# A change to a kernel

A Trainium2 kernel in raw Bass. Each change is traced through the code before it is run; then its result is given, and at the end why.

## The inputs

From the reference program:

~~~python
D_MODEL = 1024
BATCH = 1
SEQ = 256
DEPTH = 2
DEC_BATCH = 1
DEC_SEQ = 256
PAST_LEN = 128
GRID_W = 64
Q_BLOCK = 128
HEAD_DIM = 64
EPS = 1e-6
A_HEADS = 8
A_KV_HEADS = 2
A_GROUP = A_HEADS // A_KV_HEADS
A_WIDTH = A_HEADS * HEAD_DIM
A_KV_WIDTH = A_KV_HEADS * HEAD_DIM
ROT_FREQS = HEAD_DIM // 4
ROPE_THETA = 10000.0
B_HEADS = 4
B_V_DIM = 2 * HEAD_DIM
B_QK_WIDTH = B_HEADS * 2 * HEAD_DIM
B_WIDTH = B_HEADS * B_V_DIM
N_BRANCHES = 2
IN_COLS = A_WIDTH + 2 * A_KV_WIDTH + 2 * B_QK_WIDTH + B_WIDTH + N_BRANCHES * D_MODEL
REL_BUCKETS = 32
REL_MAX_DIST = 128
N_EXPERTS = 16
N_GROUPS = 4
EXPERTS_PER_GROUP = N_EXPERTS // N_GROUPS
TOP_K = 2
D_FF_EXPERT = 512
kernel_name = 'hybrid_gqa_diffattn_grouped_moe_encoder'
_drawn_inputs = setup_inputs
def setup_inputs(seed: int = 0) -> dict:
    key = jax.random.key(seed)
    ks = jax.random.split(key, 32)
    f32 = jnp.float32
    def nrm(k, shape, scale):
        return jax.random.normal(k, shape, f32) * scale
    return {
        'x_prompt': nrm(ks[0], (BATCH, SEQ, D_MODEL), 1.0),
        'x_sample': nrm(ks[1], (DEC_BATCH, DEC_SEQ, D_MODEL), 1.0),
        'c_prompt': nrm(ks[2], (BATCH, D_MODEL), 1.0),
        'c_sample': nrm(ks[3], (DEC_BATCH, D_MODEL), 1.0),
        'w_ada': nrm(ks[4], (DEPTH, D_MODEL, 6 * D_MODEL), 0.5 * D_MODEL ** -0.5),
        'b_ada': nrm(ks[5], (DEPTH, 6 * D_MODEL), 0.02),
        'norm_attn': 1.0 + nrm(ks[6], (DEPTH, D_MODEL), 0.02),
        'norm_ffn': 1.0 + nrm(ks[7], (DEPTH, D_MODEL), 0.02),
        'w_in': nrm(ks[8], (DEPTH, D_MODEL, IN_COLS), D_MODEL ** -0.5),
        'q_norm_a': 1.0 + nrm(ks[9], (DEPTH, HEAD_DIM), 0.02),
        'k_norm_a': 1.0 + nrm(ks[10], (DEPTH, HEAD_DIM), 0.02),
        'lambda_q1': nrm(ks[11], (DEPTH, HEAD_DIM), 0.1),
        'lambda_k1': nrm(ks[12], (DEPTH, HEAD_DIM), 0.1),
        'lambda_q2': nrm(ks[13], (DEPTH, HEAD_DIM), 0.1),
        'lambda_k2': nrm(ks[14], (DEPTH, HEAD_DIM), 0.1),
        'subln_b': 1.0 + nrm(ks[15], (DEPTH, B_V_DIM), 0.02),
        'rel_bias': nrm(ks[16], (REL_BUCKETS, B_HEADS), 0.5),
        'w_branch_a': nrm(ks[17], (DEPTH, A_WIDTH, D_MODEL), A_WIDTH ** -0.5),
        'w_branch_b': nrm(ks[18], (DEPTH, B_WIDTH, D_MODEL), B_WIDTH ** -0.5),
        'w_out': nrm(ks[19], (DEPTH, D_MODEL, D_MODEL), D_MODEL ** -0.5),
        'w_router': nrm(ks[20], (D_MODEL, N_EXPERTS), D_MODEL ** -0.5),
        'router_bias': nrm(ks[21], (N_EXPERTS,), 0.01),
        'w_gate': nrm(ks[22], (DEPTH, N_EXPERTS, D_MODEL, D_FF_EXPERT), D_MODEL ** -0.5),
        'w_up': nrm(ks[23], (DEPTH, N_EXPERTS, D_MODEL, D_FF_EXPERT), D_MODEL ** -0.5),
        'w_down': nrm(ks[24], (DEPTH, N_EXPERTS, D_FF_EXPERT, D_MODEL), D_FF_EXPERT ** -0.5),
        'final_norm': 1.0 + nrm(ks[25], (D_MODEL,), 0.02),
    }
def setup_inputs(seed=0):
    import zlib
    import numpy as np
    out = dict(_drawn_inputs(seed))
    spreads = {}
    factors = {'norm_attn': 3.598,
     'q_norm_a': 8.0,
     'k_norm_a': 5.418,
     'lambda_q1': 3.363,
     'lambda_k1': 3.605,
     'lambda_q2': 3.302,
     'lambda_k2': 3.561,
     'subln_b': 3.761,
     'final_norm': 2.797}
    for name, (base, spread) in spreads.items():
        noise = np.random.default_rng([zlib.crc32(name.encode()), seed]).standard_normal(out[name].shape)
        drawn = base * np.exp(spread * noise) if base else spread * noise
        out[name] = __import__('jax').numpy.asarray(drawn.astype(out[name].dtype))
    for name, factor in factors.items():
        out[name] = (out[name] * factor).astype(out[name].dtype)
    return out
~~~

## The kernel

This version passes the check below. Parts that the changes do not touch are left out, as marked.

~~~python
import math
from contextlib import ExitStack
import numpy as np
import concourse.bass as bass
from concourse import mybir
F32 = mybir.dt.float32
F32R = mybir.dt.float32r
I32 = mybir.dt.int32
ALU = mybir.AluOpType
ACT = mybir.ActivationFunctionType
AX = mybir.AxisListType.X
P = 128
D = 1024
KC = D // P
SEQ = 256
GROUPS = 2
TOK = SEQ * GROUPS
TT = TOK // P
DEPTH = 2
HD = 64
# ... lines 21 to 26 left out
NE = 16
# ... lines 28 to 34 left out
MAX_TILES = 2 * TOK // P + NE
TILE_ROWS = MAX_TILES * P
BUCKETS = 32
BIG = 1e30
CONST_COLS = {}
_at = 0
for _name, _n in (("ident", P), ("ones", P), ("bd64", P), ("rot", P), ("tri", P), ("cos", SEQ), ("sin", SEQ),
                  ("lower", EPG * EPG), ("tile_no", MAX_TILES), ("tile_at", MAX_TILES + 1), ("place", P),
                  ("expert_at", NE), ("later_at", NE), ("first_of", MAX_TILES),
                  ("tok_no", 2 * TOK // P), ("by_expert", NE), ("bucket", 512)):
    CONST_COLS[_name] = (_at, _n)
    _at += _n
CONST_W = _at
KEPT_W = CONST_COLS["bucket"][0]
RING = 6
ADA = MC * P // 512
# ... lines 51 to 63 left out
PARTS_BEFORE = 16
# ... lines 65 to 90 left out
def constants():
# ... lines 92 to 109 left out
    axis = np.where((i % HD) // 32 == 0, 0, 1)
# ... lines 111 to 118 left out
    bucket = np.where(rel > 0, 16, 0) + np.where(n < 8, n, np.minimum(large, 15))
# ... lines 120 to 134 left out
PERIODS = len(PAIRS)
# ... lines 136 to 263 left out
def build_trunk(nc, t_in, y_prompt, y_sample):
    layer_uses_of = [psum_uses(layer_uses(layer)) for layer in range(DEPTH)]
    layer_count = layer_uses_of[DEPTH - 1][1]
# ... lines 267 to 269 left out
    with ctx:
        def sb(name, shape, dt=F32):
            return ctx.enter_context(nc.sbuf_tensor(name, shape, dt))
        def sem(name):
# ... lines 274 to 279 stand in the diff
            hT = under.enter_context(nc.sbuf_tensor("hT", [P, KC, TOK], F32))
        w_lo = [sb(f"w_lo{s}", [P, 4096], F32R) for s in range(4)]
        w_hi = sb("w_hi", [P, W_BUFS, KC, P], F32R)
        x_hi = sb("x_hi", [P, KC, TOK], F32R)
        x_lo = sb("x_lo", [P, KC, TOK], F32R)
        xT = sb("xT", [P, KC, TOK])
        bias = sb("bias", [P, B_HEADS, 2, SEQ])
        rel_rows = bias[:, :, :, :].rearrange("p h t s -> p h (t s)")
        const = sb("const", [P, KEPT_W])
        with ExitStack() as under:
            zone = under.enter_context(nc.sbuf_tensor("zone", [P, 13 * 1024], F32))
# ... lines 291 to 293 left out
        def part(at, n):
            return z[:, at:at + n]
# ... lines 296 to 311 left out
        o_hi = {"ga": [part_r(11264 + 512 * c, TOK) for c in range(4)],
                "gb": [part_r((8192, 8704, 10240, 10752)[c], TOK) for c in range(4)]}
        o_lo = {"ga": [part_r(512 * c, TOK) for c in range(4)], "gb": [part_r(2048 + 512 * c, TOK) for c in range(4)]}
# ... lines 315 to 317 left out
        xg_lo = part_r(8192, 2048).rearrange("p (b c n) -> p b c n", b=2, c=KC)
        y_row = part(10240, 2048).rearrange("p (b d) -> p b d", b=2)
        aT_hi = part_r(12288, 512).rearrange("p (f n) -> p f n", f=FC)
# ... lines 321 to 326 stand in the diff
        relb = part(9216, 4)
        relb_wide = part(9220, 512).rearrange("p (h q) -> p h q", h=B_HEADS)
        bucket = part(9732, 512)
        x_square = part(12288, 1024)
        x_diag = part(11264, TOK).rearrange("p (t n) -> p t n", t=TT)
        x_rms = part(11776, 2 * TT).rearrange("p (i t) -> p i t", i=2)
        gate_rows = ring[1][:, 0:GROUPS * D].rearrange("p (g d) -> p g d", g=GROUPS)
        norm_row = ring[1][:, GROUPS * D:(GROUPS + 1) * D]
        gate_diag = ring[2][:, 0:GROUPS * D].rearrange("p (g c n) -> p g c n", g=GROUPS, c=KC)
        x_squares = ring[2][:, GROUPS * D:(GROUPS + 1) * D]
        with ExitStack() as under:
            tmp = under.enter_context(nc.sbuf_tensor("tmp", [P, 2, TOK], F32))
        br_hi = sb("br_hi", [P, 2, 4, P], F32R)
        root = sb("root", [P, 2, TOK])
        squares = root[:, :, SEQ:TOK]
        silu = tmp
        act_rows = root[:, 0, :]
        rstd = sb("rstd", [P, TOK])
        ka_turned = rstd
        params = sb("params", [P, DEPTH, PAR_W])
# ... lines 347 to 354 left out
        lam_s = part(10264, 6 * DEPTH).rearrange("p (i v l) -> p i v l", i=3, v=2)
# ... lines 356 to 362 left out
        ob_rms = sb("ob_rms", [P, 2, 2 * PERIODS])
# ... lines 364 to 368 left out
        logits = part(12288, TOK)
        tok_root2 = part(12800, TT)
        tok_rstd2 = part(12808, TT)
        spread_diag = part(8192, TOK).rearrange("p (t n) -> p t n", t=TT)
        beats = part(11392, 512).rearrange("p (i q a b) -> p i q a b", i=2, a=EPG, b=EPG)
        picked = part(11904, (TT + 1) * NE)
        rank = part(11984, (TT + 1) * NE)
# ... lines 376 to 381 stand in the diff
        reached = part(9216, 200).rearrange("p (m i) -> p m i", m=2 * TT)
        in_tile = part(9416, 192).rearrange("p (m i) -> p m i", m=2 * TT)
        at_place = part(4096, 1024).rearrange("p (m r) -> p m r", m=2 * TT)
        row_f = part(9608, 3 * MAX_TILES).rearrange("p (w i) -> p w i", w=3)
        row_i = sb("row_i", [P, 2, MAX_TILES], I32)
        row_now = sb("row_now", [P, 2, 2], I32)
        four = sb("four", [P, 4, TT])
        ends = sb("ends", [P, 2, 8 + NE])
        by_tile = zone[0:1, 10976:10976 + MAX_TILES * NE].rearrange("p (i e) -> p i e", i=MAX_TILES)
        plan_f = sb("plan_f", [1, 4 + MAX_TILES])
        plan_i = sb("plan_i", [1, 4 + MAX_TILES], I32)
# ... lines 393 to 398 left out
        def K(name, rows=P):
            at, n = CONST_COLS[name]
            return const[0:rows, at:at + n]
        names = ["mod_ready", "ada_rows", "x_hi_ready", "x_lo_ready", "w_hi_ready", "w_lo_ready",
                 "vaT_ready", "sq_ready", "sumsq_ready", "xn_ready", "h_ready_a", "h_ready_v", "qkb_ready",
                 "v_ready", "rope_in", "rope_done",                  "oa_ready", "ob_root", "got_weighed", "mix_ready", "ob_ready", "gate_ready", "m_ready", "br_hi_ready", "br_lo_ready",
# ... lines 405 to 409 left out
        S = {n: sem(n) for n in names}
# ... lines 411 to 415 left out
        w_landed = [[sem(f"w_landed{par}{k}") for k in range(3)] for par in range(2)]
        xg_landed = [sem(f"xg_landed{par}") for par in range(2)]
# ... lines 418 to 423 stand in the diff
        sp_passed = sem("sp_passed")
        passed = sem("passed")
# ... lines 426 to 430 left out
        part_used = sem("part_used")
# ... lines 432 to 436 left out
        y_ready = sem("y_ready")
        y_sent = [sem(f"y_sent{par}") for par in range(2)]
        y_stored = [sem(f"y_stored{par}") for par in range(2)]
# ... lines 440 to 443 left out
        in_rel = sem("in_rel")
# ... lines 445 to 470 left out
            def step(self, ins):
                ins.then_inc(self.handle, 1)
                self.n += 1
            def last(self):
                self.eng.wait_ge(self.handle, self.n)
# ... lines 476 to 483 left out
        def pairs_of(eng):
            eng.wait_ge(S["plan_ready"], 1)
            before = eng.value_load(plan_i[0:1, 0:1], min_val=0, max_val=(DEPTH - 1) * MAX_TILES // 2)
            rest = eng.value_load(plan_i[0:1, 2:3], min_val=NE // 2 - 1, max_val=MAX_TILES // 2 - 1)
# ... lines 488 to 499 left out
        def wait_h(eng, c):
            if c in SHIFT_ACT:
                eng.wait_ge(S["h_ready_a"], KC - len(SCALE_DVE) + SHIFT_ACT.index(c) + 1)
            else:
                eng.wait_ge(S["h_ready_v"], [k for k in range(KC) if k not in SHIFT_ACT].index(c) + 1)
        @block.sync
        def _(sp):
            def load(layer, b):
                dst = ring[SLOT[b]][:, :]
                if b.startswith("ada"):
                    src = t_in["w_ada"][layer:layer + 1, :, int(b[3:]) * 512:(int(b[3:]) + 1) * 512]\
                        .rearrange("o (p k) n -> p (o k) n", k=KC)
                    dst = dst.rearrange("p (k n) -> p k n", k=KC)
                elif b in W_IN:
                    at, n = W_IN[b]
                    src = t_in["w_in"][layer:layer + 1, :, at:at + n].rearrange("o (k p) n -> p (o k) n", p=P)
                    dst = dst[:, 0:KC * n].rearrange("p (k n) -> p k n", k=KC)
                elif b == "bra":
                    src = t_in["w_branch_a"][layer:layer + 1, :, :].rearrange("o (k p) n -> p (o k) n", p=P)
                    dst = dst.rearrange("p (k n) -> p k n", k=A_GROUP)
                elif b == "brb":
                    src = t_in["w_branch_b"][layer:layer + 1, :, :].rearrange("o (k p) n -> p (o k) n", p=P)
                    dst = dst.rearrange("p (k n) -> p k n", k=B_HEADS)
                else:
                    half = int(b[2:])
                    src = t_in["w_out"][layer:layer + 1, :, half * 512:(half + 1) * 512]\
# ... lines 526 to 534 stand in the diff
                                 y_dram.rearrange("(j t p) d -> p j t d", j=2, p=P)[:, :, t, :])\
                      .then_inc(got_rows[t], 16)
            for t in range(TT):
                x_in = t_in[("x_prompt", "x_sample")[t // 2]]
                sp.dma_start(got[0][:, t, :], x_in[0, (t % 2) * P:(t % 2 + 1) * P, :]).then_inc(in_x[t], 16)
            for layer in range(DEPTH):
                sp.wait_ge(planned, layer + 1)
                nc.sync.sem_inc(sp_passed, 1)
                before = sp.value_load(plan_i[0:1, 1:2], min_val=0, max_val=DEPTH * MAX_TILES // 2)
                for b in BLOCKS:
                    if not TURN[b]:
                        par = 0 if SLOT[b] in EXPERT_SLOTS[0] else 1
                        left = LAST_PARTS[par][EXPERT_SLOTS[par].index(SLOT[b])]
                        sp.wait_ge(part_used, before * 12 + PARTS_BEFORE - left)
# ... lines 549 to 554 stand in the diff
                for k, (name, s) in enumerate(zip(("w_gate", "w_up", "w_down"), EXPERT_SLOTS[0])):
                    sp.wait_ge(used[s], layer * SLOT_BLOCKS[s] + SLOT_BLOCKS[s])
                    sp.dma_start(ring[s][:, :].rearrange("p (k n) -> p k n", k=(KC, KC, FC)[k]),
                                 t_in[name][layer:layer + 1, 0, :, :].rearrange("o (k p) n -> p (o k) n", p=P))\
                      .then_inc(w_landed[0][k], 16)
                def load_weights(k, e, par):
                    name = ("w_gate", "w_up", "w_down")[k]
                    sp.dma_start(ring[EXPERT_SLOTS[par][k]][:, :].rearrange("p (k n) -> p k n", k=(KC, KC, FC)[k]),
                                 t_in[name][layer:layer + 1, e, :, :]
# ... lines 564 to 566 left out
                sp.wait_ge(used[s], layer * SLOT_BLOCKS[s] + SLOT_BLOCKS[s])
                load_weights(0, slice(1, 2), 1)
                load_weights(1, slice(1, 2), 1)
                sp.wait_ge(planned, layer + 2)
                nc.sync.sem_inc(sp_passed, 1)
                done_before = sp.value_load(plan_i[0:1, 0:1], min_val=0, max_val=(DEPTH - 1) * MAX_TILES // 2)
                rest = sp.value_load(plan_i[0:1, 2:3], min_val=NE // 2 - 1, max_val=MAX_TILES // 2 - 1)
                def expert_of(tile):
                    return sp.value_load(plan_i[0:1, bass.ds(tile + 4, 1)], min_val=0, max_val=NE - 1)
                sp.wait_ge(part_used, PARTS_BEFORE + done_before * 12 + 2)
                load_weights(2, slice(1, 2), 1)
                def expert(p, par):
                    at = (done_before + p) * 12 + 2 + 6 * par
                    e = expert_of(p * 2 + par + 2)
                    for k, after in enumerate((0, 2, 6)):
                        sp.wait_ge(part_used, PARTS_BEFORE + at + after)
                        load_weights(k, bass.ds(e, 1), par)
                with sp.Fori(0, rest) as p:
                    for par in range(2):
                        expert(p, par)
            sp.wait_ge(planned, DEPTH + 1)
            pairs = sp.value_load(plan_i[0:1, 1:2], min_val=0, max_val=DEPTH * MAX_TILES // 2)
            sp.wait_ge(part_used, pairs * 12 + PARTS_BEFORE - 12)
# ... lines 590 to 595 stand in the diff
                sp.dma_start(out[0, (t % 2) * P:(t % 2 + 1) * P, :], got[0][:, t, :]).then_inc(stored, 16)
            sp.wait_ge(stored, 16 * TT)
        @block.tensor
        def _(pe):
# ... lines 600 to 659 left out
            nc.tensor.sem_inc(part_used, PARTS_BEFORE)
# ... lines 661 to 698 left out
            for layer in range(DEPTH):
# ... lines 700 to 759 left out
                pe.wait_ge(S["v_ready"], 1)
# ... lines 761 to 772 left out
                def scores_b(k):
                    c, g = B_UNITS[k]
                    if k == 0:
                        pe.wait_ge(S["qkb_ready"], 8)
                        pe.wait_ge(S["v_ready"], 5)
# ... lines 778 to 926 left out
                def gate_or_up(k_, par, q, at, buffers=part_hi):
# ... lines 928 to 937 left out
                    ins.then_inc(part_used, 1)
                def down(par, q, at):
# ... lines 940 to 950 left out
                    ins.then_inc(part_used, 1)
# ... lines 952 to 957 left out
                def expert(p, par, last=False):
# ... lines 959 to 976 left out
                    pe.wait_ge(y_ready, n + 1)
                    down(par, (buf[d], 0), at + d)
                    down(par, (buf[d + 1], 1), at + d + 1)
                before, rest = pairs_of(pe)
# ... lines 981 to 1000 left out
            pe.wait_ge(y_ready, (before + rest) * 2 + 3)
# ... lines 1002 to 1007 left out
            for t in range(TT):
                pe.wait_ge(gated, t + 1)
                for half in range(2):
                    done(final_use, ("x_tok", t, half),
                         mm(bank[X_BANKS[t][half]][:, :], K("ident"), got[0][:, t, half * 512:(half + 1) * 512],
                            start=False, stop=True))
        @block.scalar
        def _(act):
            af = nc.scalar.activation
            act.dma_start(const[:, :], t_in["const"][:, 0:KEPT_W]).then_inc(in_const, 16)
            act.dma_start(cg[:, 0, :], t_in["c_prompt"].rearrange("o (p k) -> p (o k)", k=KC)).then_inc(in_c, 16)
            act.dma_start(cg[:, 1, :], t_in["c_sample"].rearrange("o (p k) -> p (o k)", k=KC)).then_inc(in_c, 16)
            act.dma_start(rows_in[0:96, 0, :], t_in["b_ada"].rearrange("l (m d) -> (l m) d", d=P)).then_inc(in_rows, 16)
            at = 0
            for name, n in (("norm_attn", 16), ("norm_ffn", 16)):
                act.dma_start(rows_in[at:at + n, 1, :], t_in[name].rearrange("l (c d) -> (l c) d", d=P))\
                    .then_inc(in_rows, 16)
                at += n
            act.dma_start(rows_in[32:34, 1, :], t_in["subln_b"]).then_inc(in_rows, 16)
            for at, name in ((34, "q_norm_a"), (36, "k_norm_a")):
                act.dma_start(rows_in[at:at + 2, 1, :].rearrange("l (two d) -> l two d", two=2),
                              t_in[name].rearrange("l (o d) -> l o d", o=1).to_broadcast([DEPTH, 2, HD]))\
                    .then_inc(in_rows, 16)
            act.dma_start(bucket[0:BUCKETS, :], t_in["const"][0:BUCKETS, KEPT_W:CONST_W]).then_inc(in_rel, 16)
            act.dma_start(relb[0:BUCKETS, :], t_in["rel_bias"]).then_inc(in_rel, 16)
            nc.scalar.sem_inc(silu_ready, 1)
            nc.scalar.sem_inc(y_ready, 1)
            for par in range(2):
                nc.scalar.sem_inc(y_stored[par], 16)
            for t in range(TT):
                act.wait_ge(in_x[t], 16)
                af(x_square, got[0][:, t, :], ACT.Square, accum_out=x_rms[:, 0, t:t + 1]).then_inc(x_mean, 1)
# ... lines 1040 to 1043 left out
            af(x_rms[:, 1, :], x_rms[:, 0, :], ACT.Sqrt, bias=eps[:, 0:1], scale=1.0 / D).then_inc(x_mean, 1)
# ... lines 1045 to 1066 left out
            def high_part(layer, n):
# ... lines 1068 to 1070 left out
                if c == 0 or n == QKV_GROUPS - 4:
                    wait_landed(act, layer, b)
                    nc.scalar.sem_inc(passed, 1)
# ... lines 1074 to 1079 left out
            def norm_split(layer):
                for what in SPLIT_ORDER:
# ... lines 1082 to 1094 left out
                    if c not in SCALE_DVE:
                        ins.then_inc(S["h_ready_a"], 1)
                        act.wait_ge(S["h_ready_a"], [k for k in range(KC) if k not in SCALE_DVE].index(c) + 1)
# ... lines 1098 to 1114 left out
            for layer in range(DEPTH):
                layer_use = layer_uses_of[layer][0]
                if layer:
                    nc.scalar.drain().then_inc(arrived, 1)
                    act.wait_ge(go, layer)
                    nc.scalar.sem_inc(passed, 1)
# ... lines 1121 to 1180 left out
                def branch_high(n):
# ... lines 1182 to 1184 left out
                    if j == 0:
                        wait_landed(act, layer, "br" + gate[1])
                        nc.scalar.sem_inc(passed, 1)
# ... lines 1188 to 1211 left out
                def values_b_out(k, own):
                    c, g = B_UNITS[k]
                    ps = wait_full(act, use, ("values_b", k))
                    for t in range(2):
                        af(squares[:, t, 0:P], ps[:, t * P:(t + 1) * P], ACT.Square, scale=inv_b[:, k % 2, 0, t:t + 1],
                           accum_out=ob_rms[:, 0, 2 * k + t:2 * k + t + 1]).then_inc(S["act_own"], 1)
# ... lines 1218 to 1305 left out
                def high(k, p, par, h, buf, at):
                    act.wait_ge(part_used, PARTS_BEFORE + at + 1 - len(part_hi))
# ... lines 1308 to 1320 left out
                def expert_begin(p, par, last=False):
# ... lines 1322 to 1325 left out
                    act.wait_ge(part_used, PARTS_BEFORE + at)
# ... lines 1327 to 1332 left out
                def expert_end(p, par, last=False):
# ... lines 1334 to 1342 left out
                    act.wait_ge(part_used, PARTS_BEFORE + at + (4 if ends_here else 6))
                    act.wait_ge(y_stored[par], (before + p) * 16 + 16)
                    for half in range(2):
                        ins = nc.scalar.copy(y_row[:, par, half * 512:(half + 1) * 512], bank[2 + half][:, :])
                    ins.then_inc(y_ready, 1)
# ... lines 1348 to 1356 left out
                nc.scalar.sem_inc(passed, 1)
                high(0, 0, 1, 0, 2, before * 12 + 4)
                expert_begin(0, 0)
                before, rest = pairs_of(act)
# ... lines 1361 to 1369 left out
                expert_end(rest, 1, last=True)
# ... lines 1371 to 1378 left out
            def tok_rms(t):
                for half in range(2):
                    ps = wait_full(act, final_use, ("x_tok", t, half))
                    af(x_squares[:, half * 512:(half + 1) * 512], ps[:, :], ACT.Square,
                       accum_out=four[:, half, t:t + 1]).then_inc(tok_squares, 1)
                act.wait_ge(tok_squares, 3 * t + 2)
                af(four[:, 2, t:t + 1], four[:, 0, t:t + 1], ACT.Identity, bias=eps[:, 0:1], scale=1.0 / D)\
                    .then_inc(tok_squares, 1)
                act.wait_ge(tok_squares, 3 * t + 3)
                af(four[:, 3, t:t + 1], four[:, 1, t:t + 1], ACT.Sqrt, bias=four[:, 2, t:t + 1], scale=1.0 / D)\
                    .then_inc(tok_root, 1)
            for t in range(TT):
                act.wait_ge(got_rows[t], DEPTH * 16)
                af(got[0][:, t, :], got[0][:, t, :], ACT.Identity, scale=gw[:, 0, t:t + 1])\
                    .then_inc(S["got_weighed"], 1)
                if t >= 2:
                    tok_rms(t - 2)
            for t in range(TT - 2, TT):
                tok_rms(t)
        @block.vector
        def _(dve):
            v = nc.vector
            own0 = Own(dve, zeroed)
# ... lines 1402 to 1409 left out
            def bias_table():
                dve.wait_ge(in_rel, 16 * 2)
                v.tensor_copy(relb_wide[0:BUCKETS, :, :],
                              relb[0:BUCKETS, :].unsqueeze(2).to_broadcast([BUCKETS, B_HEADS, P])).then_inc(set_bias, 1)
            def lam_products():
# ... lines 1415 to 1418 left out
                v.tensor_reduce(lam_s[:, 0, :, :], lam_pr, AX, ALU.add).then_inc(set_dve, 1)
# ... lines 1420 to 1458 left out
            def low_part(n):
                b, c = W_GROUPS[n]
                dve.wait_ge(S["w_hi_ready"], n + 1)
                v.tensor_tensor(group_view(w_lo[SLOT[b]], b, c), group_view(ring[SLOT[b]], b, c),
                                w_hi[:, n % W_BUFS, :, :].bitcast(F32), ALU.subtract).then_inc(S["w_lo_ready"], 1)
            def norm_scale(c):
                if c not in SCALE_DVE:
                    v.tensor_tensor(hT[:, c, :], xT[:, c, :], rstd[:, :], ALU.mult).then_inc(S["xn_ready"], 1)
# ... lines 1467 to 1504 left out
            def ada_finish(own, which, m0, m1):
                bada = cur[:, PAR["b_ada"] + m0:PAR["b_ada"] + m1]
                own.step(v.tensor_tensor(mod[:, m0:m1, :], mod[:, m0:m1, :],
                                         bada.unsqueeze(2).to_broadcast([P, m1 - m0, GROUPS]), ALU.add))
# ... lines 1509 to 1511 left out
                own.step(v.scalar_tensor_tensor(mul1[:, which, :, :], mod[:, sc_:sc_ + KC, :], 1.0,
                                                cur[:, at:at + KC].unsqueeze(2).to_broadcast([P, KC, GROUPS]),
                                                ALU.add, ALU.mult))
# ... lines 1515 to 1521 left out
            def add_gated(use, key, j, which):
                ps = wait_full(dve, use, key)
                for g in range(GROUPS):
                    x = xT[:, j, g * SEQ:(g + 1) * SEQ]
                    ins = v.scalar_tensor_tensor(x, ps[:, g * SEQ:(g + 1) * SEQ],
                                                 mod[:, 3 * KC * which + 2 * KC + j, g:g + 1], x, ALU.mult, ALU.add)
                freed(ins, use, key)
# ... lines 1529 to 1535 stand in the diff
                    add_gated(use, ("back", c), c, 1)
                for n in range(1, W_BUFS):
                    low_part(n)
            for layer in range(DEPTH):
# ... lines 1540 to 1549 left out
                if layer == 0:
# ... lines 1551 to 1558 left out
                    own.step(v.tensor_copy(rstd[:, :], ps[:, :]))
                    own.last()
                    v.sem_inc(free[use[("sumsq", 0)][0]], 1)
# ... lines 1562 to 1568 stand in the diff
                    ada_sum(own, i)
                ada_finish(own, 0, 0, 4 * ADA_FIRST)
                if layer:
# ... lines 1572 to 1585 left out
                for q in QKV_ORDER:
# ... lines 1587 to 1612 left out
                    elif q == "turn_va" or q[:2] == "vb":
# ... lines 1614 to 1617 left out
                        v.sem_inc(S["v_ready"], 1)
# ... lines 1619 to 1622 left out
                def branch_low(n):
# ... lines 1624 to 1627 left out
                    v.tensor_tensor(w_lo[at][:, :].rearrange("p (k n) -> p k n", k=4)[:, :, cols],
                                    ring[at][:, :].rearrange("p (k n) -> p k n", k=4)[:, :, cols],
                                    br_hi[:, n % 2, :, :].bitcast(F32), ALU.subtract).then_inc(S["br_lo_ready"], 1)
# ... lines 1631 to 1702 left out
                def out_low(n):
# ... lines 1704 to 1709 left out
                    v.scalar_tensor_tensor(o_lo["gb"][n - 4], bank[b][:, :], cur[:, PAR["subln"]:PAR["subln"] + 1],
                                           o_hi["gb"][n - 4].bitcast(F32), ALU.mult, ALU.subtract)\
# ... lines 1712 to 1714 left out
                def rows_scale(c):
                    rows = qbT[:, c, :].rearrange("p (g t d) -> p g t d", g=GROUPS, t=2)
                    factor = ob_rms[:, 0, :].rearrange("p (g c t) -> p c g t", g=GROUPS, c=B_HEADS)[:, c, :, :]
# ... lines 1718 to 1722 left out
                own.step(v.reciprocal(ob_rms[:, 0, :], ob_rms[:, 1, :]))
# ... lines 1724 to 1726 left out
                def merged_low(c):
                    dve.wait_ge(S["x_hi_ready"], KC + c + 1)
                    v.tensor_tensor(x_lo[:, c, :], mT[:, c, :], x_hi[:, c, :].bitcast(F32), ALU.subtract)\
                        .then_inc(S["x_lo_ready"], 1)
                for n, (gate, y, j) in enumerate(steps):
# ... lines 1732 to 1737 stand in the diff
                    if 1 <= n <= 4:
                        out_low(3 + n)
# ... lines 1740 to 1745 left out
                    if y == "yb":
# ... lines 1747 to 1749 left out
                        v.tensor_tensor(mT[:, j, :], mT[:, j, :], root[:, j % 2, :], ALU.add)\
# ... lines 1751 to 1771 left out
                def first_gate_low(h):
                    dve.wait_ge(part_hi_ready, earlier * 12 + h + 1)
                    cols = slice(h * 2048, (h + 1) * 2048)
                    v.tensor_tensor(w_low[first_gate][:, cols], ring[first_gate][:, cols], gate_hi_first[h].bitcast(F32),
                                    ALU.subtract).then_inc(part_lo_ready, 1)
# ... lines 1777 to 1783 left out
                sm = [small[:, i, :] for i in range(10)]
# ... lines 1785 to 1853 left out
                for t in range(TT):
                    v.tensor_scalar(in_first[:, t, :], K("place"), rank[:, t * NE:t * NE + 1],
                                    picked[:, t * NE:t * NE + 1], ALU.is_equal, ALU.mult).then_inc(S["first_ready"], 1)
# ... lines 1857 to 1871 left out
                end = ends[:, a, 8:8 + NE]
# ... lines 1873 to 1899 left out
                own.step(v.tensor_tensor(in_tile, in_tile, K("tok_no").unsqueeze(2).to_broadcast([P, 2 * TT, MAX_TILES]),
                                         ALU.mult))
# ... lines 1902 to 1919 left out
                def expert(p, par, last=False):
# ... lines 1921 to 1930 left out
                    dve.wait_ge(part_used, PARTS_BEFORE + at + 2)
# ... lines 1932 to 1972 left out
                own.step(v.tensor_scalar(row_f[:, 2, :], row_f[:, 1, :], TOK - 0.5, -float(TOK), ALU.is_ge, ALU.mult))
                own.last()
                own.step(v.tensor_tensor(row_f[:, 0, :], row_f[:, 1, :], row_f[:, 2, :], ALU.add))
# ... lines 1976 to 1985 left out
                for j in range(2):
                    own.step(v.tensor_reduce(gw[:, j, :], wide[:, 1 + j, :, :], AX, ALU.add))
                own.last()
                own.step(v.tensor_tensor(four[:, 1, :], gw[:, 0, :], gw[:, 1, :], ALU.add))
                own.last()
                own.step(v.reciprocal(four[:, 2, :], four[:, 1, :]))
                own.last()
# ... lines 1993 to 1998 stand in the diff
                    for par in range(2):
                        expert(p, par)
                for par in range(2):
                    expert(rest, par, last=True)
            dve.wait_ge(part_used, (before + rest) * 12 + (PARTS_BEFORE + 12 - 8))
            for g in range(GROUPS):
# ... lines 2005 to 2013 stand in the diff
                v.tensor_tensor(got[0][:, t, :], got[0][:, t, :], gate_rows[:, t // 2, :], ALU.mult).then_inc(gated, 1)
            def scaled_rows(t):
# ... lines 2016 to 2018 left out
                for half in range(2):
                    ps = wait_full(dve, final_use, ("x_tok", t, half))
                    cols = slice(half * 512, (half + 1) * 512)
# ... lines 2022 to 2027 stand in the diff
            gated_sum(3)
            for t in range(1, TT):
                scaled_rows(t)
        @block.gpsimd
        def _(pool):
            for v, name in enumerate(("lambda_q1", "lambda_k1", "lambda_q2", "lambda_k2")):
                pool.dma_start(lam_in[:, v, :, :].rearrange("p l d -> p (l d)"),
                               t_in[name].rearrange("l d -> (l d)").partition_broadcast(P)).then_inc(in_pool, 16)
            pool.dma_start(w_rout[:, :, :], t_in["w_router"].rearrange("(k p) e -> p k e", p=P)).then_inc(in_pool, 16)
            pool.dma_start(rb[:, :], t_in["router_bias"].partition_broadcast(P)).then_inc(in_pool, 16)
            for layer in range(DEPTH):
                if layer:
                    pool.wait_ge(go, layer)
                    nc.gpsimd.sem_inc(passed, 1)
                if layer == 0:
                    pool.wait_ge(rel_ready, 1)
                    pool.dma_start(rel_dram, rel_rows).then_inc(rel_out, 16)
                    pool.wait_ge(rel_out, 16)
                    for t in range(2):
# ... lines 2047 to 2052 stand in the diff
                def gather(par, index):
                    pool.indirect_dma_start(xg[:, par, :], None, h2_dram,
                                            bass.IndirectOffsetOnAxis(ap=index, axis=0),
                                            bounds_check=TOK - 1, oob_is_err=False).then_inc(xg_landed[par], 16)
                def scatter(par, index):
                    pool.indirect_dma_start(y_dram, bass.IndirectOffsetOnAxis(ap=index, axis=0), y_row[:, par, :],
                                            None, bounds_check=2 * TOK - 1, oob_is_err=False).then_inc(y_sent[par], 16)
                pool.wait_ge(S["index_ready"], 1)
                pool.wait_ge(h2_out, layer * (16 * TT) + 16 * TT)
                nc.gpsimd.sem_inc(passed, 1)
                gather(1, row_i[:, 0, 1:2])
                before, rest = pairs_of(pool)
                def index_of(which, tile, par):
                    now = row_now[:, which, par:par + 1]
                    nc.gpsimd.tensor_copy(now, row_i[:, which, bass.ds(tile, 1)]).then_inc(index_now, 1)
                    nc.gpsimd.drain()
                    return now
                def fetch(p, par):
                    pool.wait_ge(xgT_done, (before + p) * 2 + par + 1)
                    nc.gpsimd.sem_inc(passed, 1)
                    gather(par, index_of(0, p * 2 + par + 2, par))
                def send(p, par):
                    index = index_of(1, p * 2 + par, par)
                    pool.wait_ge(y_ready, (before + p) * 2 + par + 2)
                    nc.gpsimd.sem_inc(passed, 1)
                    scatter(par, index)
                def sent(p, par):
                    pool.wait_ge(y_sent[par], (before + p) * 16 + 16)
                    nc.gpsimd.sem_inc(y_stored[par], 16)
                fetch(0, 0)
                send(0, 0)
                with pool.Fori(0, rest - 1) as p:
                    fetch(p, 1)
                    sent(p, 0)
                    send(p, 1)
                    fetch(p + 1, 0)
                    sent(p, 1)
                    send(p + 1, 0)
                fetch(rest - 1, 1)
                sent(rest - 1, 0)
                send(rest - 1, 1)
                sent(rest - 1, 1)
# ... lines 2095 to 2101 stand in the diff
        "w_branch_b", "w_out", "w_router", "router_bias", "w_gate", "w_up", "w_down", "final_norm"]
def kernel(**inputs):
    import concourse.bacc as bacc
    from concourse.bass_utils import run_bass_kernel_spmd
    nc = bacc.Bacc("TRN2", target_bir_lowering=False, num_devices=1)
    arrays, t_in = {}, {}
    given = {name: np.ascontiguousarray(inputs[name]) for name in _INS}
    given["const"] = constants()
    for name, a in given.items():
        arrays[f"in_{name}"] = a
        t_in[name] = nc.dram_tensor(f"in_{name}", a.shape, mybir.dt.from_np(a.dtype), kind="ExternalInput").ap()
    outs = [nc.dram_tensor(f"out_{i}", (1, SEQ, D), F32, kind="ExternalOutput").ap() for i in range(2)]
    build_trunk(nc, t_in, *outs)
    r = run_bass_kernel_spmd(nc, [arrays], core_ids=[0])
    return tuple(r.results[0][f"out_{i}"] for i in range(2))
~~~

## The check

Each version is built for the chip and then run in the instruction-level simulator with its race detector on. The run must end, and the outputs must be finite and agree with the reference within bounds. A version can fail by a data race, a semaphore race, a deadlock, NaN or inf, wrong values, a read of memory that it has not written, or a refusal by the build. The simulator fills memory that was never written with NaN and refuses most reads of bytes that still belong to an earlier tile.

## Change 1, to the kernel above

~~~diff
--- before.py
+++ after.py
@@ -274,6 +274,7 @@
             return ctx.enter_context(nc.semaphore(name))
         h2_dram = nc.dram_tensor("rows_by_token", (TOK, D), F32, kind="Internal").ap()
         y_dram = nc.dram_tensor("y_by_choice", (2 * TOK, D), F32, kind="Internal").ap()
+        y_last = [nc.dram_tensor(f"y_of_last_tile{l}", (TOK, D), F32, kind="Internal").ap() for l in range(DEPTH)]
         rel_dram = nc.dram_tensor("bias_by_distance", (P, B_HEADS, 512), F32, kind="Internal").ap()
         with ExitStack() as under:
             ring = [under.enter_context(nc.sbuf_tensor(f"ring{s}", [P, 4096], F32)) for s in range(RING)]
@@ -321,6 +322,7 @@
         aT_lo = part_r(12800, 512).rearrange("p (f n) -> p f n", f=FC)
         got_both = part(0, 8192).rearrange("p (j t d) -> p j t d", j=2, t=TT)
         got = (part(0, 4096).rearrange("p (t d) -> p t d", t=TT), part(4096, 4096).rearrange("p (t d) -> p t d", t=TT))
+        got_last = part(8192, 4096).rearrange("p (t d) -> p t d", t=TT)
         rows_in = part(8192, 256).rearrange("p (b d) -> p b d", b=2)
         lam_in = part(8448, 512).rearrange("p (v l d) -> p v l d", v=4, l=DEPTH)
         lam_pr = part(8960, 256).rearrange("p (v l d) -> p v l d", v=2, l=DEPTH)
@@ -376,6 +378,7 @@
         order_in = part(12064, 64)
         first_two = part(12128, 64)
         gw = sb("gw", [P, 2, TT])
+        gw_last = ob_rms[:, 0, 0:TT]
         in_first = tmp[:, 1, :].rearrange("p (t n) -> p t n", t=TT)
         slots = part(11368, 2 * TT).rearrange("p (i t) -> p i t", i=2)
         slot_place = part(11376, 4 * TT).rearrange("p (i m) -> p i m", i=2)
@@ -418,6 +421,9 @@
         h2_out = sem("h2_out")
         index_now = sem("index_now")
         got_rows = [sem(f"got_rows{t}") for t in range(TT)]
+        last_rows = [sem(f"last_rows{t}") for t in range(TT)]
+        zero_set = sem("zero_set")
+        zero_out = sem("zero_out")
         arrived = sem("arrived")
         go = sem("go")
         planned = sem("planned")
@@ -526,9 +532,15 @@
                         .rearrange("o (k p) n -> p (o k) n", p=P)
                     dst = dst.rearrange("p (k n) -> p k n", k=KC)
                 sp.dma_start(dst, src).then_inc(landed[SLOT[b]], 16)
+            def load_last_back(pairs, layer):
+                sp.wait_ge(y_stored[1], pairs * 16 + 16)
+                nc.sync.sem_inc(sp_passed, 1)
+                for t in range(TT):
+                    sp.dma_start(got_last[:, t, :], y_last[layer - 1][t * P:(t + 1) * P, :]).then_inc(last_rows[t], 16)
             def load_rows_back(pairs, layer):
-                for par in range(2):
-                    sp.wait_ge(y_stored[par], pairs * 16 + 16)
+                sp.wait_ge(part_used, pairs * 12 + PARTS_BEFORE - 2)
+                sp.wait_ge(y_stored[0], pairs * 16 + 16)
+                sp.wait_ge(y_stored[1], pairs * 16)
                 nc.sync.sem_inc(sp_passed, 1)
                 for t in range(TT):
                     sp.dma_start(got_both[:, :, t, :],
@@ -549,6 +561,7 @@
                         nc.sync.sem_inc(sp_passed, 1)
                     if b == "qa" and layer:
                         load_rows_back(before, layer)
+                        load_last_back(before, layer)
                     if TURN[b]:
                         sp.wait_ge(used[SLOT[b]], layer * SLOT_BLOCKS[SLOT[b]] + TURN[b])
                     load(layer, b)
@@ -590,6 +603,7 @@
             nc.sync.sem_inc(sp_passed, 1)
             sp.dma_start(norm_row, t_in["final_norm"].partition_broadcast(P)).then_inc(in_norm_row, 16)
             load_rows_back(pairs, DEPTH)
+            load_last_back(pairs, DEPTH)
             for t in range(TT):
                 sp.wait_ge(y_rows, 2 * t + 2)
                 out = (y_prompt, y_sample)[t // 2]
@@ -1529,7 +1543,12 @@
             def combine(own, use, layer, nth):
                 for t in range(TT):
                     dve.wait_ge(S["got_weighed"], nth * TT + t + 1)
-                    v.scalar_tensor_tensor(got[0][:, t, :], got[1][:, t, :], gw[:, 1, t:t + 1], got[0][:, t, :],
+                    own.step(v.scalar_tensor_tensor(got[0][:, t, :], got[1][:, t, :], gw[:, 1, t:t + 1],
+                                                    got[0][:, t, :], ALU.mult, ALU.add))
+                for t in range(TT):
+                    dve.wait_ge(last_rows[t], layer * 16)
+                    own.last()
+                    v.scalar_tensor_tensor(got[0][:, t, :], got_last[:, t, :], gw_last[:, t:t + 1], got[0][:, t, :],
                                            ALU.mult, ALU.add).then_inc(S["mix_ready"], 1)
                 low_part(0)
                 for c in range(KC):
@@ -1562,7 +1581,6 @@
                     for c in range(1, KC, 2):
                         b, n = use[("back", c)]
                         dve.wait_ge(free[b], n + 1)
-                own.step(v.memset(by_tile[:, 0, :], 0.0))
                 own.step(v.tensor_copy(cur[:, :], params[:, layer, :]))
                 own.last()
                 for i in range(ADA_FIRST):
@@ -1732,6 +1750,8 @@
                     if n + 1 < len(steps):
                         branch_low(n + 1)
                     if n + 1 == len(steps):
+                        if layer == 0:
+                            dve.wait_ge(zero_out, 16 * (2 + DEPTH) * TT)
                         for c in range(4):
                             merged_low(c)
                     dve.wait_ge(S["gate_ready"], n + 1)
@@ -1993,6 +2013,25 @@
                 for j in range(2):
                     own.step(v.tensor_tensor(gw[:, j, :], gw[:, j, :], four[:, 2, :], ALU.mult))
                 own.last()
+                def mask_last():
+                    own.step(v.tensor_scalar(sm[0][:, 0:1], end[:, NE - 1:NE], 0.5, NE / 2 - 0.75, ALU.mult, ALU.add))
+                    own.last()
+                    own.step(v.tensor_copy(sm[1][:, 0:1].bitcast(I32), sm[0][:, 0:1]))
+                    own.last()
+                    own.step(v.tensor_copy(sm[2][:, 0:1], sm[1][:, 0:1].bitcast(I32)))
+                    own.last()
+                    own.step(v.tensor_scalar(sm[0][:, 0:1], sm[2][:, 0:1], 2.0, 2.0, ALU.mult, ALU.add))
+                    own.last()
+                    own.step(v.tensor_scalar(sm[3][:, 0:2 * TT], slot_place[:, 0, :], sm[0][:, 0:1], None,
+                                             ALU.is_equal))
+                    own.last()
+                    weights = gw[:, :, :].rearrange("p j t -> p (j t)")
+                    own.step(v.tensor_tensor(sm[4][:, 0:2 * TT], weights, sm[3][:, 0:2 * TT], ALU.mult))
+                    own.last()
+                    own.step(v.tensor_tensor(weights, weights, sm[4][:, 0:2 * TT], ALU.subtract))
+                    own.step(v.tensor_tensor(gw_last, sm[4][:, 0:TT], sm[4][:, TT:2 * TT], ALU.add))
+                    own.last()
+                mask_last()
                 low(0, 1, 0, 2, before * 12 + 4)
                 before, rest = pairs_of(dve)
                 with dve.Fori(0, rest) as p:
@@ -2005,9 +2044,14 @@
                 for c in range(KC):
                     v.tensor_scalar(gate_diag[:, g, c, :], K("ident"), mod[:, 5 * KC + c, g:g + 1], None, ALU.mult)\
                         .then_inc(diag_ready, 1)
-            def gated_sum(t):
+            def choices_sum(t):
                 dve.wait_ge(S["got_weighed"], TT + t + 1)
                 own.step(v.scalar_tensor_tensor(got[0][:, t, :], got[1][:, t, :], gw[:, 1, t:t + 1], got[0][:, t, :],
+                                                ALU.mult, ALU.add))
+                own.last()
+            def gated_sum(t):
+                dve.wait_ge(last_rows[t], DEPTH * 16)
+                own.step(v.scalar_tensor_tensor(got[0][:, t, :], got_last[:, t, :], gw_last[:, t:t + 1], got[0][:, t, :],
                                                 ALU.mult, ALU.add))
                 own.last()
                 dve.wait_ge(gate_rows_ready, 2 * GROUPS)
@@ -2022,6 +2066,8 @@
                     v.scalar_tensor_tensor(got[0][:, t, cols], ps[:, :], four[:, 0, t:t + 1], norm_row[:, cols],
                                            ALU.mult, ALU.mult).then_inc(y_rows, 1)
             dve.wait_ge(in_norm_row, 16)
+            for t in range(TT):
+                choices_sum(t)
             for t in range(3):
                 gated_sum(t)
             scaled_rows(0)
@@ -2047,6 +2093,14 @@
                         src = bass.AP(tensor=rel_dram.tensor, offset=SEQ - 1 - t * P,
                                       ap=[[B_HEADS * 512 - 1, P], [512, B_HEADS], [1, SEQ]])
                         pool.dma_start(bias[:, :, t, :], src).then_inc(rel_back, 16)
+                    pool.wait_ge(S["v_ready"], 5)
+                    nc.gpsimd.memset(hT[:, 0:2, :], 0.0).then_inc(zero_set, 1)
+                    pool.wait_ge(zero_set, 1)
+                    zeros = hT[:, 0:2, :].rearrange("p c t -> p (c t)")
+                    for to in [y_dram] + y_last:
+                        for t in range(to.shape[0] // P):
+                            pool.dma_start(to[t * P:(t + 1) * P, :], zeros).then_inc(zero_out, 16)
+                    pool.wait_ge(zero_out, 16 * (2 + DEPTH) * TT)
                 for t in range(TT):
                     pool.wait_ge(S["rows_ready"], TT + t + 1)
                     pool.dma_start(h2_dram[t * P:(t + 1) * P, :], rows_tok[:, t, :]).then_inc(h2_out, 16)
@@ -2095,7 +2149,11 @@
                 send(rest, 0)
                 sent(rest, 0)
                 nc.gpsimd.sem_inc(arrived, 1)
-                send(rest, 1)
+                index = index_of(0, rest * 2 + 1, 1)
+                pool.wait_ge(y_ready, (before + rest) * 2 + 3)
+                nc.gpsimd.sem_inc(passed, 1)
+                pool.indirect_dma_start(y_last[layer], bass.IndirectOffsetOnAxis(ap=index, axis=0), y_row[:, 1, :],
+                                        None, bounds_check=TOK - 1, oob_is_err=False).then_inc(y_sent[1], 16)
                 sent(rest, 1)
 _INS = ["x_prompt", "x_sample", "c_prompt", "c_sample", "w_ada", "b_ada", "norm_attn", "norm_ffn", "w_in", "q_norm_a",
         "k_norm_a", "lambda_q1", "lambda_k1", "lambda_q2", "lambda_k2", "subln_b", "rel_bias", "w_branch_a",
~~~

### Trace

1. Hunks in order:
 - New DRAM tensors `y_last[0..1]`, each (512, 1024).
 - `got_last` = `part(8192, 4096)`, columns 8192 to 12287.
 - `gw_last` = `ob_rms[:, 0, 0:4]`.
 - Semaphores `last_rows[t]`, `zero_set` and `zero_out`.
 - `load_last_back` added; `load_rows_back` gets weaker waits; both are called at `qa` and at the end.
 - `combine` split into two passes.
 - The memset of `by_tile[:, 0, :]` removed.
 - A DVE wait on `zero_out` before `merged_low`, layer 0 only.
 - `mask_last` after the normalisation of `gw`.
 - `choices_sum` and `gated_sum` at the end.
 - Pool zero fill from `hT[:, 0:2, :]`.
 - The last tile scattered to `y_last[layer]` by token index.

2. Zero counts. `y_dram` has 1024 rows, so 8 DMAs; each `y_last` has 512, so 4. The sum is 8 + 4 + 4 = 16. The wait is `16 * (2 + DEPTH) * TT` = 16 × 16 = 256, and 16 DMAs add 256. Each source is [128, 2 × 512] viewed as [128, 1024], and each target is [128, 1024]. The memset increments `zero_set`, and the pool waits for it before the first DMA. The pool waits for all 256 before any scatter, so zero writes and scatter writes are ordered.

3. Does the memset destroy something live? `hT` comes from the closed `under` stack, after six rings of 4096 columns: columns 24576 to 28671 from that base. After closing, `w_lo` takes 16384, `w_hi` takes `W_BUFS * 1024`, and `x_hi` and `x_lo` take 4096 each. With `W_BUFS` of 4, `x_lo` would lie exactly on `hT`, but the value is left out. The new DVE wait before `merged_low`, which writes `x_lo`, fits that overlap.

4. Under that overlap the memset must follow the PE's reads of the low half of h. The wait is `v_ready >= 5`: one for `turn_va` and four for the `vb` entries, the same value that precedes `scores_b`. Whether the gate projections read `x_lo` later is in left-out PE lines. No printed line shows such a read. This stays a risk.

5. The other side: `merged_low(0)` and `(1)` write `x_lo` after `zero_out` 256, so the source reads have finished. Could that wait be circular? The pool needs only `rel_ready`, `rel_out`, `v_ready` and its own memset and DMAs, all earlier than this DVE point. No cycle appears.

6. `load_rows_back`. `y_stored[par]` starts at 16 and gains 16 per pair. For 8 pairs its final value is 144. `y_stored[0] >= 144` covers every tile of parity 0. `y_stored[1] >= 128` covers all but the last tile, whose rows no longer go to `y_dram`. Each increment follows `y_sent` at a full multiple of 16, and the Trainium skill page "DMA: Bandwidth & Descriptors" says the full count means the data has landed. The DRAM read is ordered behind its writers.

7. Destination of that load: columns 0 to 8191. `part_used >= 8*12 + 16 - 2` = 110 of 112 leaves two `down` parts unfinished, from `down(par, (buf[d], 0), ...)` and `buf[d + 1]`. Are their buffers in columns 0 to 8191? The definitions and the last `buf` list are left out. `aT_hi` and `aT_lo` are at 12288 and 12800, outside the range. This is the second open point; the count of exactly two suggests a choice by buffer, but the printed lines do not settle it.

8. `got_last` covers `xg_lo` (8192 to 10239), `y_row` (10240 to 12287) and the routing scratch. Its load waits `y_stored[1] >= 144`: the final scatter has read `y_row`, and that follows the ACT copy, which follows PE's last down. Parity 0 was covered by the preceding call. So the earlier users are finished.

9. The removed memset wrote columns 10976 to 10991 on partition 0. `got_last[:, 2, :]` covers 10240 to 11263, so keeping it would have met the new load. Does a later read need those zeros? `o_hi["gb"][3]` covers 10752 to 11263 and is written in attention, after the memset and before routing. If `z` is the zone from column zero, those zeros could not reach the plan anyway. The removal loses no surviving value.

10. The last scatter. `index_of(0, rest*2 + 1, 1)` takes the token index: `row_f[1]` less 512 where at least 511.5. Choice 700 gives 188; choice 188 gives 188. Both choices of a token are distinct experts, and one tile holds one expert, so no index repeats. A padding choice must exceed 1023 to be dropped by `2 * TOK - 1`; reduced by 512 it is at least 512, and the new bound 511 drops it. `index_now`, the drain, the `y_ready` value (`(before + rest)*2 + 3`) and the target semaphore equal those of `send(rest, 1)`.

11. `mask_last`. If `end[NE-1]` counts tiles past the first 16, values 0, 1, 2 and 8 give 7.25, 7.75, 8.25 and 11.25; nearest conversion gives 7, 8, 8, 11, which are among the admitted values of `rest`. Doubling plus two gives 2*rest + 2: 16, 18, 18, 24, a one-based number of the last tile. Whether `slot_place` is one-based is left out. The eight entries match `p (j t)`. Each dependent DVE step has `own.last()` before it; the two final steps read `sm[4]` and write disjoint places.

12. Lifetime of `slot_place`, columns 11376 to 11391: it lies in `y_row[:, 1]`. ACT writes that half only after a tile is computed from DVE's later `expert` work, so the mask reads first. `gw_last` lies in `ob_rms`: layer 0 writes it after its attention, layer 1's `combine` reads it before `values_b_out` rewrites the accumulators. `mix_ready` lies between. Layer 1 rewrites it after that attention.

13. Values. Rows absent from `y_dram` in layer 0 are zeros; in layer 1 they are finite leftovers, multiplied by a masked weight of 0. Rows absent from `y_last` are zeros. No NaN enters a product. In `combine` the second pass waits `last_rows[t] >= 16*layer` and `own.last()`; at layer 1 that is 16. The final `gated_sum` waits 32, after `choices_sum(t)` ended with `own.last()`. `y_last[layer - 1]` is 0 and then 1.

14. Semaphore resets: `last_rows` and `zero_out` accumulate. The pool reads `v_ready` before its own `arrived`, so layer 0's reset cannot precede that wait. SP's additional wait follows an already needed `sp_passed` increment and is on an accumulating semaphore.

15. Forecast: no certain fault was met. The riskiest access is the early write of columns 0 to 8191 behind `part_used`, with the pool memset over `hT` next; the printed closing lines are the `pairs * 12 + PARTS_BEFORE - 2` wait and the pair `v_ready` 5 and `zero_out`. If either is short, the result would be a data race. A pass is more likely.

Verdict before the run: it passes the check (chance of passing: 68 in 100).

### Result

The version failed with a data race.

~~~text
RaceCondition: Single-core race (core 0)
READ(x_lo) without proper synchronization with prior op WRITE(hT) which is Pool instruction #14, but this READ is only synchronized with Pool instructions through #4.
Prior Instruction I-10394 :  PL Memset wait:S[v_ready]>=5 out=[dt.float32@hT_set:[[4096, 128], [1, 1024]]] mode=Const constant=0  update:S[zero_set]++1
Current Instruction I-1586 :  PE Matmult out=[dt.float32@bank2_set:[[512, 128], [1, 512]]] in=[dt.float32r@x_lo_set:[[4096, 128], [1, 512]], dt.float32r@w_hi_set+2048:[[4096, 128], [1, 128]]] start_tensor_calc=False stop_tensor_calc=False tile_size=(128, 128) tile_position=(0, 0) 
~~~

## Trying a fix

Step 4's risk: PE matmul I-1586 reads x_lo chunk 0, unordered with Pool's hT memset after v_ready 5. The fill must follow the h reads. DVE may overwrite chunks 0 and 1 after x_hi_ready KC + 2, merged_low's own guards, so DVE fills there.

~~~diff
--- before.py
+++ after.py
@@ -1752,4 +1752,6 @@
                     if n + 1 == len(steps):
                         if layer == 0:
+                            dve.wait_ge(S["x_hi_ready"], KC + 2)
+                            v.memset(hT[:, 0:2, :], 0.0).then_inc(zero_set, 1)
                             dve.wait_ge(zero_out, 16 * (2 + DEPTH) * TT)
                         for c in range(4):
@@ -2094,6 +2096,4 @@
                                       ap=[[B_HEADS * 512 - 1, P], [512, B_HEADS], [1, SEQ]])
                         pool.dma_start(bias[:, :, t, :], src).then_inc(rel_back, 16)
-                    pool.wait_ge(S["v_ready"], 5)
-                    nc.gpsimd.memset(hT[:, 0:2, :], 0.0).then_inc(zero_set, 1)
                     pool.wait_ge(zero_set, 1)
                     zeros = hT[:, 0:2, :].rearrange("p c t -> p (c t)")
~~~

The memset now stands where merged_low already overwrites the same chunks, behind the same counts; Pool's DMAs follow zero_set, and DVE waits for zero_out before reusing them. A deadlock needs ACT's second merged x_hi chunk to wait for merged_low(0), which is unlikely. The weaker part_used wait of load_rows_back could still hide a second race, since its buffers are left out. A pass is more likely than not. Chance of passing: 72 in 100.

The patched version deadlocked.

~~~text
DeadlockException: Deadlock detected!
simulate(): machine quiescent with 50 timeline(s) still parked — deadlock:
  core 0 I-10332: parked on SemWait { wait: SyncWait { sync_type: semaphore, id: 118, ant_name: Some("got_weighed"), wait_mode: sem_ge_imm, wait_value: Some(8), wait_reg: None }, receive_overhead_ns: 7 }
  core 0 I-10334: parked on DeviceAcquire { device: Engine { engine: DVE, component: WAIT_STAGE }, role: OTHER, parts: DeviceParts { mask: 65535, mode: 0 } }
  core 0 I-10886: parked on DeviceAcquire { device: Engine { engine: PE, component: WAIT_STAGE }, role: OTHER, parts: DeviceParts { mask: 65535, mode: 0 } }
  core 0 I-10899: parked on SemWait { wait: SyncWait { sync_type: semaphore, id: 96, ant_name: Some("barrier_Pool_Activation_PE_DVE_SP_gather"), wait_mode: sem_ge_imm, wait_value: Some(4), wait_reg: None }, receive_overhead_ns: 8 }
[cut]
~~~

### A second try, on top of the first

The race over x_lo is no longer reported, and the run now reaches the final sums, where the change's second fault shows. DVE is parked on got_weighed >= 8, which is choices_sum(3): TT + 3 + 1. ACT's last loop gives increment 7 at t = 2 and then enters tok_rms(0) before weighing t = 3. That waits for PE's x_tok matmuls of tile 0, which wait for gated >= 1. Only gated_sum(0) gives that, and the change put all four choices_sum calls ahead of it: a cycle of DVE, ACT and PE. The message is cut, but these printed lines close the cycle. This repair lets DVE finish gated_sum(0) before it asks for the fourth weighed tile: choices_sum(3) moves to just before gated_sum(3), the place of the old wait.

~~~diff
--- before.py
+++ after.py
@@ -2069,9 +2069,10 @@
                                            ALU.mult, ALU.mult).then_inc(y_rows, 1)
             dve.wait_ge(in_norm_row, 16)
-            for t in range(TT):
+            for t in range(3):
                 choices_sum(t)
             for t in range(3):
                 gated_sum(t)
             scaled_rows(0)
+            choices_sum(3)
             gated_sum(3)
             for t in range(1, TT):
~~~

The first three choices_sum calls need got_weighed 5 to 7, all given before ACT's tok_rms(0). scaled_rows(0) follows gated_sum(0), and choices_sum(3) needs the eighth increment, which ACT gives before tok_rms(1). Each tile keeps its order of two sums with own.last() between. What remains is wrong values from mask_last, whose slot numbering is partly left out; the simulation had already passed the earlier loads and both layers' scatters. Chance of passing: 87 in 100.

The patched version passed the check.

The pass confirms that both faults are gone, in the simulator only; the patched version was not run on a chip. It cures both. DVE's fill gives up its overlap with attention, and `choices_sum(3)` its early start. The first try's "A deadlock needs ACT's second merged x_hi chunk to wait for merged_low(0)" was false: the deadlock came from the final sums. That `x_hi_ready` at `KC + 2` comes after PE's last read of the h values in those chunks rests on left-out lines; the patched run reported no race there. No other printed place needs mending.

## Why change 1 failed

An aliased buffer may be written only after the last read of the values that its bytes hold, under whichever tensor's name they are read. `S["v_ready"] >= 5` says that the value rows are ready, not that PE has finished with the low half of h, and the added DVE wait on `zero_out` ordered only `merged_low`'s later writes. Before the change no printed line wrote those bytes between their h values and `merged_low`.

The rule comes from the message, and "Trainium Architecture — The Big Picture" in the Trainium skill agrees that engines are ordered only through semaphores. A chip could be harmed too: the low half of chunks 0 and 1 could be zeroed before use (not run).

The second rule is that a wait must not stand ahead of work on which its own increment depends. Before the change each `got_weighed` wait of the final sums stood in its tile's `gated_sum`, and the fourth came after `scaled_rows(0)`.

The trace in hindsight. Step 4 named the right risk but left it open. It asked whether gate projections read `x_lo` later and answered "No printed line shows such a read"; step 15 went wrong in turning that into a likely pass. The printed code pointed the other way: `IN_COLS` holds `N_BRANCHES * D_MODEL` gate columns computed from h, DVE waits for `gate_ready` in every step, and the printed calls of `merged_low`, on chunks 0 to 3 of `x_lo`, come only at `n + 1 == len(steps)`. The message does not say to which projection I-1586 belongs, and the PE lines are left out.

No step set ACT's last loop, with its `tok_rms(t - 2)`, beside the new `choices_sum` loop. Step 13 followed the final sums only for their values and DVE's own order, so the deadlock that the second run showed was missed.

Step 7's early load stands in the patched version, whose run reported no race there.

To carry over. When an aliased buffer is borrowed as scratch, order the new write after the last read of the values that those bytes hold, under any tensor's name, and finish with the scratch before their next write. When one engine's loop is split into passes, rerun the interleaved waits of the engines that feed it.
